# A change to a kernel

A Trainium2 kernel in Tile for eight cores. Each change is traced through the code before it is run; then its result is given, and at the end why.

## The inputs

From the reference program:

~~~python
D_MODEL = 1024
BATCH = 1
SEQ = 256
DEPTH = 1
CHUNK = 64
Q_BLOCK = 128
MIX_WIDTH = D_MODEL
FOX_HEAD_DIM = 64
FOX_WIDTH = MIX_WIDTH // 2
FOX_HEADS = FOX_WIDTH // FOX_HEAD_DIM
GLA_HEADS = 4
GLA_VAL_WIDTH = MIX_WIDTH - FOX_WIDTH
GLA_VAL_DIM = GLA_VAL_WIDTH // GLA_HEADS
GLA_KEY_WIDTH = GLA_VAL_WIDTH // 2
GLA_KEY_DIM = GLA_KEY_WIDTH // GLA_HEADS
GLA_GATE_RANK = 16
GLA_GATE_TAU = 16.0
N_EXPERTS = 32
TOP_K = 4
D_FF = D_MODEL
SWIGLU_LIMIT = 7.0
SWIGLU_ALPHA = 1.702
EPS = 1e-5
PROJ_SPLITS = (FOX_WIDTH, FOX_WIDTH, FOX_WIDTH, FOX_HEADS,
               GLA_KEY_WIDTH, GLA_KEY_WIDTH, GLA_VAL_WIDTH, GLA_GATE_RANK, GLA_VAL_WIDTH)
PROJ_WIDTH = sum(PROJ_SPLITS)
kernel_name = "hybrid_fox_gla_moe_block"
_drawn_inputs = setup_float32
def setup_float32(seed: int = 0) -> dict:
    key = jax.random.key(0)
    ks = jax.random.split(key, 20)
    f32 = jnp.float32
    nrm = lambda k, shape, s: jax.random.normal(k, shape, f32) * s
    return {
        "x": jax.random.normal(ks[0], (BATCH, SEQ, D_MODEL), f32),
        "norm1_g": 1.0 + nrm(ks[1], (DEPTH, D_MODEL), 0.02),
        "w_in": nrm(ks[2], (DEPTH, D_MODEL, PROJ_WIDTH), D_MODEL ** -0.5),
        "fox_f_bias": jnp.linspace(1.0, 5.0, FOX_HEADS, dtype=f32)[None] + nrm(ks[3], (DEPTH, FOX_HEADS), 0.1),
        "gla_gate_up": nrm(ks[4], (DEPTH, GLA_GATE_RANK, GLA_KEY_WIDTH), GLA_GATE_RANK ** -0.5),
        "gla_gate_bias": nrm(ks[5], (DEPTH, GLA_KEY_WIDTH), 0.1),
        "gla_norm_g": 1.0 + nrm(ks[6], (DEPTH, GLA_VAL_DIM), 0.02),
        "w_out": nrm(ks[7], (DEPTH, MIX_WIDTH, D_MODEL), MIX_WIDTH ** -0.5),
        "norm2_g": 1.0 + nrm(ks[8], (DEPTH, D_MODEL), 0.02),
        "router_w": nrm(ks[9], (DEPTH, D_MODEL, N_EXPERTS), D_MODEL ** -0.5),
        "router_b": nrm(ks[10], (DEPTH, N_EXPERTS), 0.01),
        "exp_w_in": nrm(ks[11], (DEPTH, N_EXPERTS, D_MODEL, 2 * D_FF), D_MODEL ** -0.5),
        "exp_b_in": nrm(ks[12], (DEPTH, N_EXPERTS, 2 * D_FF), 0.02),
        "exp_w_out": nrm(ks[13], (DEPTH, N_EXPERTS, D_FF, D_MODEL), D_FF ** -0.5),
        "exp_b_out": nrm(ks[14], (DEPTH, N_EXPERTS, D_MODEL), 0.02),
        "final_g": 1.0 + nrm(ks[15], (D_MODEL,), 0.02),
    }
def setup_float32(seed=0):
    import zlib
    import numpy as np
    out = dict(_drawn_inputs(seed))
    spreads = {}
    factors = {'exp_b_in': 5.509, 'exp_b_out': 6.386, 'final_g': 2.861}
    for name, (base, spread) in spreads.items():
        noise = np.random.default_rng([zlib.crc32(name.encode()), seed]).standard_normal(out[name].shape)
        drawn = base * np.exp(spread * noise) if base else spread * noise
        out[name] = __import__('jax').numpy.asarray(drawn.astype(out[name].dtype))
    for name, factor in factors.items():
        out[name] = (out[name] * factor).astype(out[name].dtype)
    return out
def setup_inputs():
    return {k: jnp.asarray(v).astype(jnp.bfloat16) for k, v in setup_float32(0).items()}
~~~

## The kernel

This version passes the check below.

~~~python
from contextlib import ExitStack
import concourse.bass as bass
from concourse import mybir
ALL = ("core_a", "core_b", "hbm")
BF = mybir.dt.bfloat16
F32 = mybir.dt.float32
HF = mybir.dt.float16
OP = mybir.AluOpType
AF = mybir.ActivationFunctionType
AX = mybir.AxisListType
RG = [list(range(8))]
EPS = 1e-5
CAP = 64
NEG = -1.0e30
DEPTH = 4
A2A = "R (S p) (g f) -> S (p g) R f"
AGP = "R (p g) f -> S (R p) (g f)"
PG = dict(p=16, g=8)
def input_shard_spec():
    return {
        "w_in": (None, ALL, None),
        "exp_w_in": (None, ALL, None, None),
        "exp_b_in": (None, ALL, None),
        "exp_w_out": (None, ALL, None, None),
        "exp_b_out": (None, ALL, None),
    }
def kernel(tc, ins, outs):
    nc = tc.nc
    V, A, G, PE, SP = nc.vector, nc.scalar, nc.gpsimd, nc.tensor, nc.sync
    ds = bass.ds
    out = outs[0]
    x = ins["x"]
    psp = SP.partition_id()
    pac = A.partition_id()
    pgp = G.partition_id()
    pdv = V.partition_id()
    def after(inst, prev, sync=False):
        cls = mybir.DependencyClass.Sync if sync else mybir.DependencyClass.NoSync
        tc.add_manual_dep(inst.ins, prev.ins.name,
                          mybir.DependencyInfo(cls, mybir.DependencyReason.DATA), reason="order")
    class Chain:
        def __init__(self):
            self.prev = None
        def __call__(self, inst):
            if self.prev is not None:
                after(inst, self.prev)
            self.prev = inst
            return inst
    peq, acq, dvq = Chain(), Chain(), Chain()
    with ExitStack() as stack:
        wp = stack.enter_context(tc.sbuf_pool(name="wring", bufs=1))
        sb = stack.enter_context(tc.sbuf_pool(name="keep", bufs=1))
        pp = stack.enter_context(tc.psum_pool(name="ps", bufs=8))
        mstack = ExitStack()
        mx = mstack.enter_context(tc.sbuf_pool(name="mix", bufs=1))
        def bank(dt=F32):
            return pp.tile([128, 512] if dt == F32 else [128, 1024], dt, tag="b", name="b")
        A.preload_act_table_set("natural_log_exp_and_others")
        wrow = mx.tile([128, 3096], BF, name="wrow")
        wdup = mx.tile([128, 8, 210], BF, name="wdup")
        W1 = mx.tile([128, 8, 192], BF, name="W1")
        W2 = mx.tile([128, 8, 128], BF, name="W2")
        W3 = mx.tile([128, 8, 210], BF, name="W3")
        X = [mx.tile([128, 1024], BF, name=f"X{a}") for a in range(2)]
        wi_ = ins["w_in"][0]
        SP.dma_start(out=wrow[:, 1536:3096], in_=wi_[:, 1536:3096])
        A.dma_start(out=wrow[:, 0:1536], in_=wi_[:, 0:1536])
        SP.dma_start(out=X[0][:], in_=x[0, 0:128, :])
        A.dma_start(out=X[1][:], in_=x[0, 128:256, :])
        d4 = wdup[:].rearrange("p (h t) f -> p h t f", t=2)
        def four(off):
            return wrow[:, off:off + 256].rearrange("p (h f) -> p h f", h=4).unsqueeze(2).to_broadcast([128, 4, 2, 64])
        V.tensor_copy(d4[:, :, :, 0:64], four(1544))
        V.tensor_copy(d4[:, :, :, 80:144], four(1800))
        rws = mx.tile([128, 32], BF, name="rws")
        rw = sb.tile([128, 8, 32], BF, name="rw")
        rwv = ins["router_w"][0].rearrange("(c g f) e -> c f g e", c=2, f=64)
        for c in range(2):
            A.dma_start(out=rws[c * 64:(c + 1) * 64, :].unsqueeze(1), in_=rwv[c, :, ds(pac, 1), :])
        gvs = wrow[:, 2056:2568].rearrange("p (h t f) -> p h t f", h=4, t=2)
        A.copy(d4[:, :, 0, 144:208], gvs[:, :, 1, :])
        A.copy(d4[:, :, 1, 144:208], gvs[:, :, 0, :])
        V.tensor_copy(wdup[:, :, 64:80], wrow[:, 2568:2584].unsqueeze(1).to_broadcast([128, 8, 16]))
        V.tensor_copy(wdup[:, :, 208:209], wrow[:, 1536:1544].unsqueeze(2))
        V.memset(wdup[:, :, 209:210], 0.0)
        with tc.collective(replica_groups=RG, shared_outs=[W1[:], W2[:], W3[:], rw[:]], sems=4) as cc:
            s1 = wrow[:, 0:1536].rearrange("p (s c) -> p s c", s=3)
            got = [cc.remote_dma_broadcast_einops(W1[:].rearrange("p r (s f) -> p r s f", s=3), s1, remote_sem=cc.sems[0],
                                                  rearrange="R p s (S f) -> S p R s f")]
            n3 = cc.remote_dma_broadcast_einops(W3[:], wdup[:].rearrange("p s f -> p (s f)"), remote_sem=cc.sems[2],
                                                rearrange="R p (S f) -> S p R f")
            n2 = 0
            for i, off in enumerate((2056, 2584)):
                n2 += cc.remote_dma_broadcast_einops(W2[:, :, i * 64:(i + 1) * 64], wrow[:, off:off + 512], remote_sem=cc.sems[1],
                                                     rearrange="R p (S f) -> S p R f")
            got += [n2, n3, cc.remote_dma_broadcast_einops(rw[:], rws[:], remote_sem=cc.sems[3], repeat="R p e -> S p R e")]
            for t, n, sm_ in zip((W1, W2, W3, rw), got, cc.sems):
                cc.wait_inc(sm_, n, acquire=[t[:]])
        wor = mx.tile([128, 1024], BF, name="wor")
        SP.dma_start(out=wor[0:64, :], in_=ins["w_out"][0, ds(psp * 64, 64), :])
        SP.dma_start(out=wor[64:128, :], in_=ins["w_out"][0, ds(psp * 64 + 512, 64), :])
        ident = sb.tile([128, 128], BF, name="ident")
        identf = sb.tile([128, 128], F32, name="identf")
        identh = sb.tile([128, 128], HF, name="identh")
        onesb = sb.tile([128, 128], BF, name="onesb")
        V.memset(onesb[:], 1.0)
        epst = sb.tile([128, 1], F32, name="epst")
        V.memset(epst[:], EPS)
        def sel(outap, inap, op, base, pattern, cm, fill=0.0):
            G.affine_select(out=outap, in_=inap, compare_op=op, fill=fill, base=base,
                            pattern=pattern, channel_multiplier=cm)
        sel(ident[:], onesb[:], OP.is_equal, 0, [[-1, 128]], 1)
        g1r = mx.tile([8, 128], BF, name="g1r")
        G.dma_start(out=g1r[:], in_=ins["norm1_g"][0].rearrange("(k p) -> k p", p=128))
        row = mx.tile([1, 65], BF, name="row")
        G.dma_start(out=row[:, 0:64], in_=ins["gla_norm_g"][0:1, ds((pgp % 2) * 64, 64)])
        G.dma_start(out=row[:, 64:65], in_=ins["fox_f_bias"][0:1, ds(pgp, 1)])
        gg = sb.tile([8, 2, 2, 64], BF, name="gg")
        for i, nm_ in enumerate((ins["norm2_g"][0], ins["final_g"])):
            G.dma_start(out=gg[:, i, :, :], in_=nm_.rearrange("(c g f) -> g c f", c=2, f=64))
        up = mx.tile([32, 64], BF, name="up")
        G.dma_start(out=up[0:16, :], in_=ins["gla_gate_up"][0, :, ds((pgp // 2) * 64, 64)])
        G.dma_start(out=up[16:17, :], in_=ins["gla_gate_bias"][0:1, ds((pgp // 2) * 64, 64)])
        V.tensor_copy(identh[:], ident[:])
        V.tensor_copy(identf[:], ident[:])
        nuinc = mx.tile([128, 256], BF, name="nuinc")
        V.memset(nuinc[:], -1.0)
        sel(nuinc[:, 0:128], nuinc[:, 0:128], OP.is_ge, 0, [[1, 128]], -1)
        m1 = mx.tile([128, 128], BF, name="m1")
        sel(m1[:], onesb[:], OP.is_gt, 0, [[-1, 128]], 1)
        m0 = mx.tile([128, 128], BF, name="m0")
        h0 = mx.tile([128, 128], BF, name="h0")
        V.memset(m0[64:128, :], 0.0)
        V.memset(h0[64:128, :], 0.0)
        V.memset(h0[0:64, :], 1.0)
        V.tensor_copy(m0[0:64, :], m1[0:64, :])
        negm = mx.tile([128, 128], BF, name="negm")
        V.memset(negm[:], 0.0)
        sel(negm[:], negm[:], OP.is_ge, 0, [[-1, 128]], 1, fill=NEG)
        glT = mx.tile([32, 256], HF, name="glT")
        V.memset(glT[:], 1.0)
        ustr = sb.tile([128, 128], BF, name="ustr")
        sel(ustr[:], onesb[:], OP.is_gt, 0, [[1, 128]], -1)
        iot = sb.tile([128, CAP], F32, name="iot")
        G.iota(iot[:], pattern=[[1, CAP]], base=1, channel_multiplier=0, allow_small_or_imprecise_dtypes=True)
        blk = sb.tile([128, 128], F32, name="blk")
        V.memset(blk[:], 1.0)
        bv = blk[:].rearrange("q (p g) -> q p g", g=8)
        sel(bv, bv, OP.is_ge, 0, [[-8, 16], [0, 8]], 1)
        sel(bv, bv, OP.is_ge, 7, [[8, 16], [0, 8]], -1)
        selb = sb.tile([128, 4, CAP], BF, name="selb")
        V.memset(selb[:], 1.0)
        sel(selb[:], selb[:], OP.is_equal, 0, [[-1, 4], [0, CAP]], 1)
        bi = sb.tile([128, 2048], BF, name="bi")
        V.memset(bi[:], 0.0)
        bo = sb.tile([128, 1024], BF, name="bo")
        V.memset(bo[:], 0.0)
        cT = sb.tile([128, 2, 128], HF, name="cT")
        V.memset(cT[:], 0.0)
        xo = sb.tile([128, 2, 2, 64], BF, name="xo")
        xov = x[0].rearrange("(a q) (c g f) -> a c q g f", a=2, c=2, f=64)
        for a in range(2):
            for c in range(2):
                G.dma_start(out=xo[:, a, c, :], in_=xov[a, c, ds(pgp * 16, 16), :, :])
        rb = sb.tile([32, 32], BF, name="rb")
        G.dma_start(out=rb[:], in_=ins["router_b"][0:1, :].to_broadcast([32, 32]))
        G.dma_start(out=bi[0:4, :], in_=ins["exp_b_in"][0])
        G.dma_start(out=bo[0:4, :], in_=ins["exp_b_out"][0])
        ss = mx.tile([128, 2], F32, name="ss")
        sq = mx.tile([128, 1024], BF, name="sq")
        r1 = mx.tile([128, 2], F32, name="r1")
        xn = [mx.tile([128, 1024], HF, name=f"xn{a}") for a in range(2)]
        g1p = bank(BF)
        PE.transpose(g1p[:, 0:8], g1r[:], ident[0:8, 0:8])
        g1T = mx.tile([128, 8], F32, name="g1T")
        V.tensor_copy(g1T[:], g1p[:, 0:8])
        xT = mx.tile([128, 8, 256], HF, name="xT")
        for a in range(2):
            A.activation(sq[:], X[a][:], AF.Square, accum_out=ss[:, a:a + 1])
            A.activation(r1[:, a:a + 1], ss[:, a:a + 1], AF.Ln, scale=1.0 / 1024, bias=epst[:, 0:1])
            A.activation(r1[:, a:a + 1], r1[:, a:a + 1], AF.Exp, scale=-0.5)
            V.tensor_scalar(xn[a][:], X[a][:], r1[:, a:a + 1], None, OP.mult)
            tp = bank(HF)
            for k in range(8):
                PE.transpose(tp[:, k * 128:(k + 1) * 128], xn[a][:, k * 128:(k + 1) * 128], identh[:])
            if a == 0:
                V.tensor_tensor(xT[:, :, 0:128], tp[:].rearrange("p (k t) -> p k t", k=8),
                                g1T[:].unsqueeze(2).to_broadcast([128, 8, 128]), OP.mult)
            else:
                for k in range(8):
                    A.activation(xT[:, k, 128:256], tp[:, k * 128:(k + 1) * 128], AF.Copy, scale=g1T[:, k:k + 1])
        pgt = bank()
        for k in range(8):
            PE.matmul(pgt[0:80, 0:256], W3[:, k, 0:80], xT[:, k, :], start=(k == 0), stop=(k == 7))
        gqT = mx.tile([64, 256], HF, name="gqT")
        V.tensor_copy(glT[0:16, :], pgt[64:80, 0:256])
        A.activation(gqT[:], pgt[0:64, 0:256], AF.Copy, scale=0.125)
        vv = mx.tile([128, 2, 64], HF, name="vv")
        gk = mx.tile([128, 2, 64], F32, name="gk")
        gv = mx.tile([128, 2, 128], HF, name="gv")
        go = mx.tile([128, 2, 64], F32, name="go")
        Z = mx.tile([128, 2, 65], F32, name="Z")
        prow = bank()
        PE.matmul(prow[:, 0:65], onesb[0:1, :], row[:], start=True, stop=True)
        ngf = mx.tile([128, 65], F32, name="ngf")
        V.tensor_copy(ngf[:], prow[:, 0:65])
        ng, fbf = ngf[:, 0:64], ngf[:, 64:65]
        pz = bank()
        for a in range(2):
            PE.matmul(pz[:, a * 64:(a + 1) * 64], glT[0:17, a * 128:(a + 1) * 128], up[0:17, :], start=True, stop=True)
        V.tensor_copy(Z[:, :, 0:64], pz[:, 0:128].rearrange("p (a c) -> p a c", a=2))
        pns = []
        for a in range(2):
            pn = bank()
            for k in range(8):
                xk = xT[:, k, a * 128:(a + 1) * 128]
                PE.matmul(pn[:, 0:129], xk, W3[:, k, 80:209], start=(k == 0), stop=False, skip_group_check=True)
                PE.matmul(pn[:, 129:193], xk, W1[:, k, 128:192], start=False, stop=False, skip_group_check=True)
                PE.matmul(pn[:, 193:321], xk, W2[:, k, :], start=False, stop=(k == 7), skip_group_check=True)
            V.tensor_scalar(Z[:, a, 64:65], pn[:, 128:129], fbf, None, OP.add)
            pns.append(pn)
        az = mx.tile([128, 2, 65], F32, name="az")
        ls = mx.tile([128, 2, 65], HF, name="ls")
        V.scalar_tensor_tensor(az[:], Z[:], -1.0, Z[:], OP.mult, OP.max)
        A.activation(az[:], az[:], AF.Exp, scale=-1.0)
        A.activation(az[:], az[:], AF.Ln, bias=1.0)
        V.scalar_tensor_tensor(ls[:], Z[:], 0.0, az[:], OP.min, OP.subtract)
        for a in range(2):
            pn = pns[a]
            V.tensor_copy(gk[:, a, :], pn[:, 0:64])
            V.tensor_copy(go[:, a, :], pn[:, 257:321])
            A.copy(gv[:, a, 0:64], pn[:, 193:257])
            A.copy(gv[:, a, 64:128], pn[:, 64:128])
            A.copy(vv[:, a, :], pn[:, 129:193])
        pqk = bank()
        for k in range(8):
            PE.matmul(pqk[:, 0:256], W1[:, k, 0:128], xT[:, k, :], start=(k == 0), stop=(k == 7))
        qT = mx.tile([64, 256], HF, name="qT")
        kT = mx.tile([64, 256], HF, name="kT")
        A.activation(qT[:], pqk[0:64, 0:256], AF.Copy, scale=0.125)
        V.tensor_copy(kT[:], pqk[64:128, 0:256])
        pk = bank()
        pkv = pk[:, 0:384].rearrange("p (i c) -> p i c", i=6)
        PE.matmul(pkv[:, 0:3, :], m1[:], ls[:, 0:1, 0:64].to_broadcast([128, 3, 64]), start=True, stop=False, skip_group_check=True)
        PE.matmul(pkv[:, 4, :], m1[:], ls[:, 1, 0:64], start=False, stop=False, skip_group_check=True)
        PE.matmul(pkv[:, 3:6:2, :], m0[:], ls[:, :, 0:64], start=False, stop=False, skip_group_check=True)
        PE.matmul(pkv[:, 1, :], h0[:], ls[:, 1, 0:64], start=False, stop=False, skip_group_check=True)
        PE.matmul(pkv[:, 2, :], onesb[:], ls[:, 1, 0:64], start=False, stop=True, skip_group_check=True)
        ek = mx.tile([128, 6, 64], F32, name="ek")
        A.activation(ek[:], pkv, AF.Exp, scale=1.0 / 16)
        kd = mx.tile([128, 6, 64], HF, name="kd")
        V.tensor_tensor(kd[:, 0:4, :], ek[:, 0:4, :], gk[:, 0:1, :].to_broadcast([128, 4, 64]), OP.mult)
        V.tensor_tensor(kd[:, 4:6, :], ek[:, 4:6, :], gk[:, 1:2, :].to_broadcast([128, 2, 64]), OP.mult)
        pr_ = mx.tile([128, 2, 256], F32, name="pr_")
        pb = mx.tile([128, 2, 256], HF, name="pb")
        sm = mx.tile([128, 2], F32, name="sm")
        nm = mx.tile([128, 2], F32, name="nm")
        sc = []
        for a in range(2):
            n = 128 * (a + 1)
            s_ = bank()
            PE.matmul(s_[:, 0:n], ls[:, 0, 64:65].to_broadcast([128, 128]), nuinc[:, 0:n], start=True, stop=False, skip_group_check=True)
            if a == 1:
                PE.matmul(s_[:, 128:256], ls[:, 1, 64:65].to_broadcast([128, 128]), nuinc[:, 0:128], start=False, stop=False, skip_group_check=True)
            PE.matmul(s_[:, a * 128:n], ident[:], negm[:], start=False, stop=False, skip_group_check=True)
            sc.append(s_)
        for a in range(2):
            n = 128 * (a + 1)
            s_ = sc[a]
            PE.matmul(s_[:, 0:n], qT[:, a * 128:(a + 1) * 128], kT[:, 0:n], start=False, stop=True, skip_group_check=True)
            V.tensor_reduce(nm[:, a:a + 1], s_[:, 0:n], AX.X, OP.max, negate=True)
            A.activation(pr_[:, a, 0:n], s_[:, 0:n], AF.Exp, bias=nm[:, a:a + 1], accum_out=sm[:, a:a + 1])
            V.reciprocal(sm[:, a:a + 1], sm[:, a:a + 1])
            V.tensor_scalar(pb[:, a, 0:n], pr_[:, a, 0:n], sm[:, a:a + 1], None, OP.mult)
        pst = bank()
        psv = pst[0:64, :].rearrange("p (j v) -> p j v", j=4)
        PE.matmul(psv[:, 1, :], kd[:, 0, :], gv[:, 0, :], start=True, stop=False, skip_group_check=True)
        PE.matmul(psv[:, 2, :], kd[:, 1, :], gv[:, 0, :], start=False, stop=False, skip_group_check=True)
        PE.matmul(psv[:, 3, :], kd[:, 2, :], gv[:, 0, :], start=False, stop=False, skip_group_check=True)
        PE.matmul(psv[:, 3, :], kd[:, 4, :], gv[:, 1, :], start=False, stop=False, skip_group_check=True)
        PE.matmul(psv[:, 0, :], kd[0:64, 3, :], gv[0:64, 0, :], start=False, stop=False, skip_group_check=True)
        PE.matmul(psv[:, 2, :], kd[0:64, 5, :], gv[0:64, 1, :], start=False, stop=True, skip_group_check=True)
        stb = mx.tile([64, 4, 128], HF, name="stb")
        V.tensor_copy(stb[:, 0:2, :], psv[:, 0:2, :])
        A.copy(stb[:, 2:4, :], psv[:, 2:4, :])
        po = bank()
        for j in range(4):
            a, h = j // 2, j % 2
            PE.matmul(po[h * 64:h * 64 + 64, a * 128:(a + 1) * 128], gqT[:, j * 64:(j + 1) * 64], stb[:, j, :],
                      start=True, stop=True)
        eg = mx.tile([128, 2, 64], F32, name="eg")
        G.tensor_scalar(eg[:], go[:], -80.0, None, OP.max)
        A.activation(eg[:], eg[:], AF.Exp, scale=-1.0)
        G.tensor_scalar(eg[:], eg[:], 1.0, None, OP.add)
        V.reciprocal(eg[:], eg[:])
        G.tensor_tensor(eg[:], eg[:], go[:], OP.mult)
        G.tensor_tensor(eg[:], eg[:], ng[:].unsqueeze(1).to_broadcast([128, 2, 64]), OP.mult)
        ptp = bank(HF)
        PE.transpose(ptp[:, 0:128], pb[:, 0, 0:128], identh[:])
        PE.transpose(ptp[:, 128:256], pb[:, 1, 0:128], identh[:])
        PE.transpose(ptp[:, 256:384], pb[:, 1, 128:256], identh[:])
        pT = mx.tile([128, 384], HF, name="pT")
        V.tensor_copy(pT[:], ptp[:, 0:384])
        feat = mx.tile([128, 256], HF, name="feat")
        pf = bank()
        PE.matmul(pf[0:64, 0:256], vv[:, 0, :], pT[:, 0:256], start=True, stop=False, skip_group_check=True)
        PE.matmul(pf[0:64, 128:256], vv[:, 1, :], pT[:, 256:384], start=False, stop=True, skip_group_check=True)
        A.copy(feat[0:64, :], pf[0:64, 0:256])
        so = mx.tile([128, 2], F32, name="so")
        for a in range(2):
            A.activation(sq[:, 0:128], po[:, a * 128:(a + 1) * 128], AF.Square, accum_out=so[:, a:a + 1])
        A.activation(so[:], so[:], AF.Ln, scale=1.0 / 128, bias=epst[:, 0:1])
        A.activation(so[:], so[:], AF.Exp, scale=-0.5)
        gl = mx.tile([128, 2, 64], HF, name="gl")
        ptg = bank(HF)
        for a in range(2):
            V.scalar_tensor_tensor(gl[:, a, :], po[:, a * 128:a * 128 + 64], so[:, a:a + 1], eg[:, a, :], OP.mult, OP.mult)
            PE.transpose(ptg[0:64, a * 128:(a + 1) * 128], gl[:, a, :], identh[:])
        V.tensor_copy(feat[64:128, :], ptg[0:64, 0:256])
        s8 = mx.tile([8, 16, 8], BF, name="s8")
        V.tensor_copy(s8[:], ident[0:8, 0:8].unsqueeze(1).to_broadcast([8, 16, 8]))
        pgg = bank()
        PE.matmul(pgg[:, 0:256], s8[:].rearrange("i p g -> i (p g)"), gg[:].rearrange("g i c f -> g (i c f)"), start=True, stop=True)
        ggt = sb.tile([128, 2, 2, 64], BF, name="ggt")
        V.tensor_copy(ggt[:], pgg[:, 0:256].rearrange("p (i c f) -> p i c f", i=2, c=2))
        g2t, gft = ggt[:, 0, :, :], ggt[:, 1, :, :]
        part = [sb.tile([128, 2, 512], HF, name=f"part{c}", tag=f"part{c}") for c in range(2)]
        recv = [sb.tile([128, 8, 2, 64], HF, name=f"recv{c}") for c in range(2)]
        with tc.collective(replica_groups=RG, shared_outs=[recv[0][:], recv[1][:]], sems=2) as cc:
            inc = [0, 0]
            for c in range(2):
                for a in range(2):
                    pw = bank()
                    PE.matmul(pw[:], feat[:, a * 128:(a + 1) * 128], wor[:, c * 512:(c + 1) * 512], start=True, stop=True)
                    V.tensor_copy(part[c][:, a, 0:256], pw[:, 0:256])
                    A.copy(part[c][:, a, 256:512], pw[:, 256:512])
                    inc[c] += cc.remote_dma_broadcast_einops(recv[c][:, :, a, :], part[c][:, a, :], remote_sem=cc.sems[c],
                                                             rearrange=A2A, sizes=PG)
            for c in range(2):
                cc.wait_inc(cc.sems[c], inc[c], acquire=[recv[c][:]])
        mstack.close()
        eb = stack.enter_context(tc.sbuf_pool(name="exp", bufs=1, reuse_waits="tile"))
        sq2 = eb.tile([128, 128], BF, name="sq2")
        hh = sb.tile([128, 2, 2, 64], F32, name="hh")
        s2 = sb.tile([128, 2], F32, name="s2")
        r2 = sb.tile([128, 2], F32, name="r2")
        n2f = sb.tile([128, 2, 2, 64], F32, name="n2f")
        n2b = sb.tile([128, 2, 2, 64], HF, name="n2b")
        N2 = [sb.tile([128, 1024], HF, name=f"N2_{a}") for a in range(2)]
        cmb = sb.tile([32, 32], F32, name="cmb")
        N2c = sb.tile([128, 2, 32], F32, name="N2c")
        nTh = sb.tile([128, 2, 128], HF, name="nTh")
        nTl = sb.tile([128, 2, 128], HF, name="nTl")
        def sum8(rc, dst, add):
            ph = bank()
            for r in range(8):
                PE.matmul(ph[:, 0:128], ident[:], rc[:, r, :, :], start=(r == 0), stop=(r == 7))
            V.tensor_tensor(dst, ph[:, 0:128].rearrange("p (a f) -> p a f", a=2), add, OP.add)
        with tc.collective(replica_groups=RG, shared_outs=[N2[0][:], N2[1][:], N2c[:]], sems=2) as cc:
            for c in range(2):
                sum8(recv[c], hh[:, :, c, :], xo[:, :, c, :])
            for a in range(2):
                A.activation(sq2[:], hh[:, a, :, :], AF.Square, accum_out=s2[:, a:a + 1])
            pb_ = bank()
            PE.matmul(pb_[:, 0:2], blk[:], s2[:], start=True, stop=True)
            A.activation(r2[:], pb_[:, 0:2], AF.Ln, scale=1.0 / 1024, bias=epst[:, 0:1])
            A.activation(r2[:], r2[:], AF.Exp, scale=-0.5)
            inc1 = 0
            pnt = bank()
            for a in range(2):
                V.scalar_tensor_tensor(n2f[:, a, :, :], hh[:, a, :, :], r2[:, a:a + 1], g2t, OP.mult, OP.mult)
                A.copy(n2b[:, a, :, :], n2f[:, a, :, :])
                for c in range(2):
                    inc1 += cc.remote_dma_broadcast_einops(N2[a][:, c * 512:(c + 1) * 512], n2b[:, a, c, :], remote_sem=cc.sems[0],
                                                           repeat=AGP, sizes=PG)
                PE.transpose(pnt[:, a * 128:(a + 1) * 128], n2f[:, a, :, :].rearrange("p c f -> p (c f)"), identf[:])
            pntv = pnt[:, 0:256].rearrange("p (a q) -> p a q", a=2)
            V.tensor_copy(nTh[:], pntv)
            V.tensor_tensor(nTl[:], pntv, nTh[:], OP.subtract)
            plg = bank()
            i = 0
            for t in (nTh, nTl):
                for g in range(8):
                    lv = t[:].rearrange("f a (p g) -> f g a p", g=8)[:, g, :, :]
                    PE.matmul(plg[0:32, 0:32], lv, rw[:, g, :], start=(i == 0), stop=(i == 15))
                    i += 1
            lg = sb.tile([32, 32], F32, name="lg")
            V.tensor_tensor(lg[:], plg[0:32, 0:32], rb[:], OP.add)
            m8 = sb.tile([32, 8], F32, name="m8")
            V.max(m8[:], lg[:])
            nmx = sb.tile([32, 1], F32, name="nmx")
            V.tensor_scalar(nmx[:], m8[:, 0:1], -1.0, None, OP.mult)
            ex = sb.tile([32, 32], F32, name="ex")
            lastexp = A.activation(ex[:], lg[:], AF.Exp, bias=nmx[:, 0:1])
            gs = sb.tile([32, 1], F32, name="gs")
            exm = sb.tile([32, 32], F32, name="exm")
            V.scalar_tensor_tensor(exm[:], lg[:], m8[:, 3:4], ex[:], OP.is_ge, OP.mult, accum_out=gs[:, 0:1])
            V.reciprocal(gs[:], gs[:])
            V.tensor_scalar(cmb[:], exm[:], gs[:, 0:1], None, OP.mult)
            inc2 = cc.remote_dma_broadcast_einops(N2c[:], cmb[:], remote_sem=cc.sems[1], repeat="R (a p) e -> S (R p) a e",
                                                  sizes=dict(p=16, a=2))
            cc.wait_inc(cc.sems[0], inc1, acquire=[N2[0][:], N2[1][:]])
            cc.wait_inc(cc.sems[1], inc2, acquire=[N2c[:]])
        silu_set = A.preload_act_table(AF.Silu)
        after(silu_set, lastexp)
        chunks = {}
        order = []
        for pr in range(2):
            for e in (2 * pr, 2 * pr + 1):
                order += [("i", e, k, 0) for k in range(8)]
            for q in range(4):
                order += [("o", pr, h, q) for h in range(2)]
        prev = []
        def issue(dst, src, free=False):
            d = SP.dma_start(out=dst, in_=src)
            if len(prev) >= DEPTH and not free:
                after(d, prev[-DEPTH], sync=True)
            prev.append(d)
            return d
        for key in order:
            kind, e, k, c = key
            t = wp.tile([128, 2048], BF, tag="w", name="w", bufs=29)
            if kind == "i":
                for hf in range(2):
                    issue(t[:, hf * 1024:(hf + 1) * 1024], ins["exp_w_in"][0, e, k * 128:(k + 1) * 128, hf * 1024:(hf + 1) * 1024])
            else:
                tv = t[:].rearrange("p (e j f) -> p e j f", e=2, j=4)
                nj = 2 if key == order[-1] else 4
                for j0 in range(0, 4, nj):
                    for i in range(2):
                        r0 = k * 512 + j0 * 128
                        src = ins["exp_w_out"][0, 2 * e + i, r0:r0 + nj * 128, c * 256:(c + 1) * 256].rearrange("(j p) f -> p j f", p=128)
                        d = issue(tv[:, i, j0:j0 + nj, :], src, free=(nj == 2 and i + j0 > 0))
                        if i == 0 and j0 == 0 and key == order[-2]:
                            gate = d
            chunks[key] = t
        cl = eb.tile([128, 2, 4], F32, name="cl")
        mk = eb.tile([128, 2, 4], HF, name="mk")
        nsel = N2c[:, :, ds(pdv * 4, 4)]
        V.tensor_scalar(mk[:], nsel, 0.0, None, OP.is_gt)
        V.tensor_copy(cl[:], nsel)
        ppos = bank()
        PE.matmul(ppos[:, 0:8], ustr[:], mk[:].rearrange("p a e -> p (a e)"), start=True, stop=False, skip_group_check=True)
        PE.matmul(ppos[:, 4:8], onesb[:], mk[:, 0, :], start=False, stop=True, skip_group_check=True)
        pos = eb.tile([128, 2, 4], F32, name="pos")
        V.scalar_tensor_tensor(pos[:], ppos[:, 0:8].rearrange("p (a e) -> p a e", a=2), 1.0, mk[:], OP.add, OP.mult)
        ovm = eb.tile([128, 8], HF, name="ovm")
        V.tensor_scalar(ovm[:], pos[:].rearrange("p a e -> p (a e)"), float(CAP), None, OP.is_gt)
        pov = bank()
        PE.matmul(pov[:, 0:8], onesb[:], ovm[:], start=True, stop=True)
        ovs = eb.tile([1, 1], F32, name="ovs")
        V.tensor_reduce(ovs[:], pov[0:1, 0:8], AX.X, OP.max)
        extra = eb.tile([128, 2, 1024], HF, name="extra")
        ovi = eb.tile([1, 1], mybir.dt.int32, name="ovi")
        V.tensor_scalar(ovi[:], ovs[:], 0.0, None, OP.is_gt)
        P = eb.tile([128, 2, 4, CAP], HF, name="P")
        Pg = eb.tile([128, 2, 4, CAP], HF, name="Pg")
        for a in range(2):
            V.tensor_tensor(P[:, a, :, :], iot[:].unsqueeze(1).to_broadcast([128, 4, CAP]),
                            pos[:, a, :].unsqueeze(2).to_broadcast([128, 4, CAP]), OP.is_equal)
        xg = eb.tile([128, 8, 4 * CAP], HF, name="xg")
        for kk in range(4):
            px = bank()
            for k2 in range(2):
                k = kk * 2 + k2
                for a in range(2):
                    PE.matmul(px[:, k2 * 256:(k2 + 1) * 256], N2[a][:, k * 128:(k + 1) * 128],
                              P[:, a, :, :].rearrange("p e s -> p (e s)"), start=(a == 0), stop=(a == 1))
            (V.tensor_copy if kk % 2 == 0 else A.copy)(xg[:, 2 * kk:2 * kk + 2, :], px[:].rearrange("p (k s) -> p k s", k=2))
        clb = eb.tile([128, 2, 4], HF, name="clb")
        PgT = eb.tile([128, 2, 256], HF, name="PgT")
        ysb = [[eb.tile([128, 256], HF, name=f"ysb{pr}{q}") for q in range(4)] for pr in range(2)]
        def gates():
            V.tensor_copy(clb[:], cl[:])
            for a in range(2):
                pgi = G.tensor_tensor(Pg[:, a, :, :], P[:, a, :, :], cl[:, a, :].unsqueeze(2).to_broadcast([128, 4, CAP]), OP.mult)
            after(G.memset(extra[:], 0.0), pgi)
            ptt = bank(HF)
            for pr in range(2):
                for a in range(2):
                    PE.transpose(ptt[:, pr * 256 + a * 128:pr * 256 + a * 128 + 128],
                                 Pg[:, a, 2 * pr:2 * pr + 2, :].rearrange("p e s -> p (e s)"), identh[:])
            V.tensor_copy(PgT[:], ptt[:, 0:512].rearrange("p (r t) -> p r t", r=2))
            pct = bank(HF)
            for a in range(2):
                PE.transpose(pct[0:4, a * 128:(a + 1) * 128], clb[:, a, :], identh[:])
            V.tensor_copy(cT[0:4, :, :], pct[0:4, 0:256].rearrange("p (a t) -> p a t", a=2))
        part2 = [[sb.tile([128, 512], HF, name=f"pt2{c}{a}") for a in range(2)] for c in range(2)]
        recv2 = [[sb.tile([128, 8, 64], HF, name=f"rc2{c}{a}") for a in range(2)] for c in range(2)]
        h2 = eb.tile([128, 2, 64], F32, name="h2")
        sq3 = eb.tile([128, 64], F32, name="sq3")
        hg = eb.tile([128, 2, 2, 64], F32, name="hg")
        s3 = eb.tile([128, 2, 2], F32, name="s3")
        r3 = eb.tile([128, 2], F32, name="r3")
        ob = [eb.tile([128, 2, 64], BF, name=f"ob{a}") for a in range(2)]
        def warm(t, n):
            for _ in range(n):
                peq(PE.matmul(t[:], ident[:], bo[:, 0:512], start=True, stop=True))
        def warm64(t, n):
            for _ in range(n):
                peq(PE.matmul(t[0:64, 0:256], ident[:, 0:64], bo[:, 0:256], start=True, stop=True))
        def gemm1(e, each=None):
            pg, pl = bank(), bank()
            def dst(m):
                return (pg if m < 8 else pl)[:, (m % 8) * 64:(m % 8) * 64 + 64]
            for m in range(16):
                peq(PE.matmul(dst(m), bi[:, m * 128:(m + 1) * 128], selb[:, e, :], start=(m % 8 == 0), stop=False, skip_group_check=True))
            for k in range(8):
                w = chunks[("i", e, k, 0)]
                for m in range(16):
                    peq(PE.matmul(dst(m), w[:, m * 128:(m + 1) * 128], xg[:, k, e * CAP:(e + 1) * CAP],
                                  start=False, stop=(k == 7), skip_group_check=True))
                if each is not None:
                    each(k)
            gm = eb.tile([128, 512], F32, name="gm", bufs=2)
            lm = eb.tile([128, 512], F32, name="lm", bufs=2)
            uu = eb.tile([128, 512], F32, name="uu", bufs=2)
            ac = eb.tile([128, 512], HF, name="ac", bufs=2)
            V.tensor_scalar(gm[:], pg[:], 7.0, None, OP.min)
            si = A.activation(uu[:], gm[:], AF.Silu, scale=1.702)
            V.tensor_scalar(lm[:], pl[:], 7.0, -7.0, OP.min, OP.max)
            V.scalar_tensor_tensor(ac[:], lm[:], 1.0, uu[:], OP.add, OP.mult)
            return ac, si
        def gemm2(pr, q, h, py, acts):
            w = chunks[("o", pr, h, q)][:].rearrange("p (e j f) -> p e j f", e=2, j=4)
            for jj in range(4):
                j = h * 4 + jj
                for i in range(2):
                    peq(PE.matmul(py[i * 64:i * 64 + 64, 0:256], acts[i][:, j * 64:(j + 1) * 64], w[:, i, jj, :],
                                  start=(j == 0), stop=(j == 7)))
        def overflow():
            gx = eb.tile([128, 2, 4], F32, name="gx")
            acf = eb.tile([128, 256], HF, name="acf")
            xTf = [sb.tile([128, 4, 256], HF, name=f"xTf{i}", tag=f"part{i}") for i in range(2)]
            actT = [sb.tile([128, 2, 256], HF, name=f"actT{i}", tag=f"fin{i // 2}{i % 2}") for i in range(4)]
            V.scalar_tensor_tensor(gx[:], pos[:], float(CAP), cl[:], OP.is_gt, OP.mult)
            for kk in range(4):
                px = bank()
                for k2 in range(2):
                    for a in range(2):
                        k = kk * 2 + k2
                        PE.matmul(px[:, k2 * 256 + a * 128:k2 * 256 + a * 128 + 128], N2[a][:, k * 128:(k + 1) * 128], identh[:], start=True, stop=True)
                V.tensor_copy(xTf[kk // 2][:, (kk % 2) * 2:(kk % 2) * 2 + 2, :], px[:].rearrange("p (k t) -> p k t", k=2))
            def wload2(src, off):
                t = eb.tile([128, 8, 256], BF, name="wf", bufs=2)
                G.dma_start(out=t[:], in_=src.rearrange("(k p) c -> p k c", p=128)[:, :, off:off + 256])
                return t
            for e in range(4):
                one = selb[:, e, 0:1].to_broadcast([128, 128])
                for sl in range(4):
                    o0, o1 = sl * 256, 1024 + sl * 256
                    wg, wl = wload2(ins["exp_w_in"][0, e], o0), wload2(ins["exp_w_in"][0, e], o1)
                    for a in range(2):
                        ph = bank()
                        PE.matmul(ph[:, 0:256], one, bi[:, o0:o0 + 256], start=True, stop=False, skip_group_check=True)
                        PE.matmul(ph[:, 256:512], one, bi[:, o1:o1 + 256], start=False, stop=False, skip_group_check=True)
                        for k in range(8):
                            xk = xTf[k // 4][:, k % 4, a * 128:(a + 1) * 128]
                            PE.matmul(ph[:, 0:256], xk, wg[:, k, :], start=False, stop=(k == 7), skip_group_check=True)
                            PE.matmul(ph[:, 256:512], xk, wl[:, k, :], start=False, stop=(k == 7), skip_group_check=True)
                        gm = eb.tile([128, 512], F32, name="gm", bufs=2)
                        lm = eb.tile([128, 512], F32, name="lm", bufs=2)
                        uu = eb.tile([128, 512], F32, name="uu", bufs=2)
                        V.tensor_scalar(gm[:, 0:256], ph[:, 0:256], 7.0, None, OP.min)
                        A.activation(uu[:, 0:256], gm[:, 0:256], AF.Silu, scale=1.702)
                        V.tensor_scalar(lm[:, 0:256], ph[:, 256:512], 7.0, -7.0, OP.min, OP.max)
                        V.scalar_tensor_tensor(acf[:], lm[:, 0:256], 1.0, uu[:, 0:256], OP.add, OP.mult)
                        pt = bank(HF)
                        for i in range(2):
                            PE.transpose(pt[:, i * 128:(i + 1) * 128], acf[:, i * 128:(i + 1) * 128], identh[:])
                        V.tensor_copy(actT[sl][:, :, a * 128:(a + 1) * 128], pt[:, 0:256].rearrange("p (i t) -> p i t", i=2))
                for q in range(4):
                    w2 = wload2(ins["exp_w_out"][0, e], q * 256)
                    for a in range(2):
                        py = bank()
                        for j in range(8):
                            PE.matmul(py[:, 0:256], actT[j // 2][:, j % 2, a * 128:(a + 1) * 128], w2[:, j, :], start=(j == 0), stop=(j == 7))
                        gm = eb.tile([128, 512], F32, name="gm", bufs=2)
                        V.tensor_scalar(gm[:, 0:256], py[:, 0:256], gx[:, a, e:e + 1], 1.0 / 1.702, OP.mult, OP.mult)
                        xs = extra[:, a, q * 256:(q + 1) * 256]
                        V.tensor_tensor(xs, xs, gm[:, 0:256], OP.add)
        acts = [gemm1(0)[0], gemm1(1)[0]]
        gates()
        ET = mybir.EngineType
        engs = (ET.PE, ET.Activation, ET.DVE, ET.Pool)
        flag = nc.values_load(ovi[0:1, 0:1], engines=engs, min_val=0, max_val=1)
        before = peq.prev
        for arm in tc.Switch({e: flag for e in engs}, 2):
            peq.prev = before
            if arm == 1:
                overflow()
            for q in range(4):
                py = bank()
                for h in range(2):
                    gemm2(0, q, h, py, acts)
                if q % 2 == 0:
                    V.tensor_scalar(ysb[0][q][:], py[:, 0:256], 1.0 / 1.702, None, OP.mult)
                else:
                    A.activation(ysb[0][q][:], py[:, 0:256], AF.Copy, scale=1.0 / 1.702)
        peq.prev = None
        fin = [[sb.tile([128, 512], BF, name=f"fin{a}{c}", tag=f"fin{a}{c}") for c in range(2)] for a in range(2)]
        with tc.collective(replica_groups=RG, shared_outs=[recv2[c][a][:] for c in range(2) for a in range(2)], sems=3) as cc:
            a2, _ = gemm1(2)
            pas, phs, pys = {}, [], []
            def each(k):
                if 3 < k:
                    c, a = (k - 4) // 2, k % 2
                    t = pas[c, a] = bank()
                    peq(PE.matmul(t[:], cT[:, a, :], bo[:, c * 512:(c + 1) * 512], start=True, stop=False, skip_group_check=True))
                    peq(PE.matmul(t[:], identh[:], extra[:, a, c * 512:(c + 1) * 512], start=False, stop=False, skip_group_check=True))
                    for q in range(2):
                        peq(PE.matmul(t[:, q * 256:(q + 1) * 256], PgT[:, 0, a * 128:(a + 1) * 128], ysb[0][2 * c + q][:],
                                      start=False, stop=False, skip_group_check=True))
                if k == 7:
                    for a in range(2):
                        phs.append(bank())
                        peq(PE.matmul(phs[a][:, 0:128], identf[:], hh[:, a, :, :], start=True, stop=False, skip_group_check=True))
                    pys.append(bank())
                    warm(pys[0], 2)
            a3, lastsilu = gemm1(3, each)
            acts = [a2, a3]
            sqs = A.preload_act_table_set("sqrt_and_others")
            after(sqs, lastsilu)
            def total(c):
                p0, p1 = (phs[a][:, c * 64:(c + 1) * 64] for a in range(2))
                for a in range(2):
                    for r in range(8):
                        peq(PE.matmul(phs[a][:, c * 64:(c + 1) * 64], identh[:], recv2[c][a][:, r, :], start=False, stop=(r == 7), skip_group_check=True))
                A.activation(sq2[:, 0:64], p0, AF.Square, accum_out=s3[:, c, 0:1])
                dvq(V.tensor_copy(h2[:, c, :], p1))
                dvq(V.scalar_tensor_tensor(sq3[:], h2[:, c, :], 1.0, h2[:, c, :], OP.mult, OP.mult, accum_out=s3[:, c, 1:2]))
                dvq(V.tensor_tensor(hg[:, 0, c, :], p0, gft[:, c, :], OP.mult))
                dvq(V.tensor_tensor(hg[:, 1, c, :], h2[:, c, :], gft[:, c, :], OP.mult))
            inc = [0, 0, 0]
            def combine(q):
                c, hs = q // 2, slice((q % 2) * 256, (q % 2) * 256 + 256)
                for a in range(2):
                    peq(PE.matmul(pas[c, a][:, hs], PgT[:, 1, a * 128:(a + 1) * 128], ysb[1][q][:], start=False, stop=True, skip_group_check=True))
                    (V.tensor_copy if a == 0 else A.copy)(part2[c][a][:, hs], pas[c, a][:, hs])
                    if q == 1:
                        after(G.tensor_copy(part2[0][a][0:1, 0:2], part2[0][a][0:1, 0:2]), gate, sync=True)
                    if q % 2 == 1:
                        inc[c + c * a] += cc.remote_dma_broadcast_einops(recv2[c][a][:], part2[c][a][:], remote_sem=cc.sems[c + c * a],
                                                                         rearrange=A2A, sizes=PG)
            for q in range(4):
                if q > 0:
                    pys.append(bank())
                py = pys[q]
                if q < 3:
                    warm64(py, 2)
                    gemm2(1, q, 0, py, acts)
                    if q > 0:
                        combine(q - 1)
                    gemm2(1, q, 1, py, acts)
                    V.tensor_scalar(ysb[1][q][:], py[:, 0:256], 1.0 / 1.702, None, OP.mult)
                else:
                    halves = [py, bank()]
                    warm64(py, 2)
                    def mm(h, i, j):
                        w = chunks[("o", 1, h, 3)][:].rearrange("p (e j f) -> p e j f", e=2, j=4)
                        for z in range(2):
                            peq(PE.matmul(halves[z][i * 64:i * 64 + 64, 0:128], acts[i][:, j * 64:(j + 1) * 64],
                                          w[:, i, j % 4, z * 128:(z + 1) * 128], start=(j == 0), stop=(j == 7)))
                    for j in range(4):
                        for i in range(2):
                            mm(0, i, j)
                    combine(2)
                    for j in (4, 6):
                        for i in range(2):
                            mm(1, i, j)
                            mm(1, i, j + 1)
                    V.tensor_scalar(ysb[1][3][:, 0:128], halves[0][:, 0:128], 1.0 / 1.702, None, OP.mult)
                    A.activation(ysb[1][3][:, 128:256], halves[1][:, 0:128], AF.Copy, scale=1.0 / 1.702)
            combine(3)
            cc.wait_inc(cc.sems[0], inc[0], acquire=[recv2[0][0][:], recv2[0][1][:]])
            total(0)
            for a in range(2):
                cc.wait_inc(cc.sems[1 + a], inc[1 + a], acquire=[recv2[1][a][:]])
        with tc.collective(replica_groups=RG, shared_outs=[fin[a][c][:] for a in range(2) for c in range(2)], sems=4) as cc:
            pb3 = bank()
            warm(pb3, 2)
            peq(PE.matmul(pb3[:, 0:2], blk[:], s3[:, 0, :], start=True, stop=False))
            total(1)
            peq(PE.matmul(pb3[:, 0:2], blk[:], s3[:, 1, :], start=False, stop=True))
            sr = A.activation(r3[:], pb3[:, 0:2], AF.Sqrt, scale=1.0 / 1024, bias=epst[:, 0:1])
            after(sr, sqs)
            V.reciprocal(r3[:], r3[:])
            V.tensor_scalar(ob[0][:], hg[:, 0, :, :], r3[:, 0:1], None, OP.mult)
            A.activation(ob[1][:], hg[:, 1, :, :], AF.Copy, scale=r3[:, 1:2])
            pieces = [(a, c) for a in range(2) for c in range(2)]
            got = [cc.remote_dma_broadcast_einops(fin[a][c][:], ob[a][:, c, :], remote_sem=cc.sems[n], repeat=AGP, sizes=PG)
                   for n, (a, c) in enumerate(pieces)]
            for n, (a, c) in enumerate(pieces):
                cc.wait_inc(cc.sems[n], got[n], acquire=[fin[a][c][:]])
                (SP if n % 2 == 0 else A).dma_start(out=out[0, a * 128:(a + 1) * 128, c * 512:(c + 1) * 512], in_=fin[a][c][:])
~~~

## The check

Each version is built for the chip and then run in the instruction-level simulator with its race detector on. The run must end, and the outputs must be finite and agree with the reference within bounds. A version can fail by a data race, a semaphore race, a deadlock, NaN or inf, wrong values, a read of memory that it has not written, or a refusal by the build. The simulator fills memory that was never written with NaN and refuses most reads of bytes that still belong to an earlier tile. Tile gives a tile its slot at its first write; tiles of one tag take their slots in the order in which the code first writes them, while other ready work may be reordered; a deadlock over slots is found when the kernel is built.

## Change 1, to the kernel above

~~~diff
--- before.py
+++ after.py
@@ -1,4 +1,5 @@
 from contextlib import ExitStack
+from itertools import cycle
 import concourse.bass as bass
 from concourse import mybir
 ALL = ("core_a", "core_b", "hbm")
@@ -499,19 +500,25 @@
         def warm64(t, n):
             for _ in range(n):
                 peq(PE.matmul(t[0:64, 0:256], ident[:, 0:64], bo[:, 0:256], start=True, stop=True))
-        def gemm1(e, each=None):
-            pg, pl = bank(), bank()
+        def gemm1_part(e, st, ks, each=None):
+            if not st:
+                st += [bank(), bank()]
             def dst(m):
-                return (pg if m < 8 else pl)[:, (m % 8) * 64:(m % 8) * 64 + 64]
-            for m in range(16):
-                peq(PE.matmul(dst(m), bi[:, m * 128:(m + 1) * 128], selb[:, e, :], start=(m % 8 == 0), stop=False, skip_group_check=True))
-            for k in range(8):
+                return st[m // 8][:, (m % 8) * 64:(m % 8) * 64 + 64]
+            if ks[0] == 0:
+                for m in range(16):
+                    peq(PE.matmul(dst(m), bi[:, m * 128:(m + 1) * 128], selb[:, e, :], start=(m % 8 == 0), stop=False, skip_group_check=True))
+            for k in ks:
                 w = chunks[("i", e, k, 0)]
                 for m in range(16):
                     peq(PE.matmul(dst(m), w[:, m * 128:(m + 1) * 128], xg[:, k, e * CAP:(e + 1) * CAP],
                                   start=False, stop=(k == 7), skip_group_check=True))
                 if each is not None:
                     each(k)
+        def gemm1(e, each=None, st=None, ks=range(8)):
+            st = [] if st is None else st
+            gemm1_part(e, st, ks, each)
+            pg, pl = st
             gm = eb.tile([128, 512], F32, name="gm", bufs=2)
             lm = eb.tile([128, 512], F32, name="lm", bufs=2)
             uu = eb.tile([128, 512], F32, name="uu", bufs=2)
@@ -528,14 +535,14 @@
                 for i in range(2):
                     peq(PE.matmul(py[i * 64:i * 64 + 64, 0:256], acts[i][:, j * 64:(j + 1) * 64], w[:, i, jj, :],
                                   start=(j == 0), stop=(j == 7)))
-        def overflow():
+        def overflow(fb, hb):
             gx = eb.tile([128, 2, 4], F32, name="gx")
             acf = eb.tile([128, 256], HF, name="acf")
             xTf = [sb.tile([128, 4, 256], HF, name=f"xTf{i}", tag=f"part{i}") for i in range(2)]
             actT = [sb.tile([128, 2, 256], HF, name=f"actT{i}", tag=f"fin{i // 2}{i % 2}") for i in range(4)]
             V.scalar_tensor_tensor(gx[:], pos[:], float(CAP), cl[:], OP.is_gt, OP.mult)
             for kk in range(4):
-                px = bank()
+                px = next(fb)
                 for k2 in range(2):
                     for a in range(2):
                         k = kk * 2 + k2
@@ -551,7 +558,7 @@
                     o0, o1 = sl * 256, 1024 + sl * 256
                     wg, wl = wload2(ins["exp_w_in"][0, e], o0), wload2(ins["exp_w_in"][0, e], o1)
                     for a in range(2):
-                        ph = bank()
+                        ph = next(fb)
                         PE.matmul(ph[:, 0:256], one, bi[:, o0:o0 + 256], start=True, stop=False, skip_group_check=True)
                         PE.matmul(ph[:, 256:512], one, bi[:, o1:o1 + 256], start=False, stop=False, skip_group_check=True)
                         for k in range(8):
@@ -565,14 +572,14 @@
                         A.activation(uu[:, 0:256], gm[:, 0:256], AF.Silu, scale=1.702)
                         V.tensor_scalar(lm[:, 0:256], ph[:, 256:512], 7.0, -7.0, OP.min, OP.max)
                         V.scalar_tensor_tensor(acf[:], lm[:, 0:256], 1.0, uu[:, 0:256], OP.add, OP.mult)
-                        pt = bank(HF)
+                        pt = hb
                         for i in range(2):
                             PE.transpose(pt[:, i * 128:(i + 1) * 128], acf[:, i * 128:(i + 1) * 128], identh[:])
                         V.tensor_copy(actT[sl][:, :, a * 128:(a + 1) * 128], pt[:, 0:256].rearrange("p (i t) -> p i t", i=2))
                 for q in range(4):
                     w2 = wload2(ins["exp_w_out"][0, e], q * 256)
                     for a in range(2):
-                        py = bank()
+                        py = next(fb)
                         for j in range(8):
                             PE.matmul(py[:, 0:256], actT[j // 2][:, j % 2, a * 128:(a + 1) * 128], w2[:, j, :], start=(j == 0), stop=(j == 7))
                         gm = eb.tile([128, 512], F32, name="gm", bufs=2)
@@ -581,16 +588,20 @@
                         V.tensor_tensor(xs, xs, gm[:, 0:256], OP.add)
         acts = [gemm1(0)[0], gemm1(1)[0]]
         gates()
+        st2 = []
+        gemm1_part(2, st2, range(2))
         ET = mybir.EngineType
         engs = (ET.PE, ET.Activation, ET.DVE, ET.Pool)
         flag = nc.values_load(ovi[0:1, 0:1], engines=engs, min_val=0, max_val=1)
         before = peq.prev
+        abanks, hbank = [bank() for _ in range(4)], bank(HF)
         for arm in tc.Switch({e: flag for e in engs}, 2):
             peq.prev = before
+            banks = cycle(abanks)
             if arm == 1:
-                overflow()
+                overflow(banks, hbank)
             for q in range(4):
-                py = bank()
+                py = next(banks)
                 for h in range(2):
                     gemm2(0, q, h, py, acts)
                 if q % 2 == 0:
@@ -600,7 +611,7 @@
         peq.prev = None
         fin = [[sb.tile([128, 512], BF, name=f"fin{a}{c}", tag=f"fin{a}{c}") for c in range(2)] for a in range(2)]
         with tc.collective(replica_groups=RG, shared_outs=[recv2[c][a][:] for c in range(2) for a in range(2)], sems=3) as cc:
-            a2, _ = gemm1(2)
+            a2, _ = gemm1(2, st=st2, ks=range(2, 8))
             pas, phs, pys = {}, [], []
             def each(k):
                 if 3 < k:
~~~

### Trace

1. Hunks in order.
 - `cycle` is imported.
 - `gemm1` is split. `gemm1_part(e, st, ks, each)` draws two banks of tag `b` into `st` if it is empty, writes the bias matmuls when `ks[0] == 0`, then runs the k loop. `gemm1` calls it, unpacks `pg, pl = st`, and keeps the activation part.
 - `overflow(fb, hb)` takes its float banks by `next(fb)` and its fp16 bank as `hb`.
 - Before the Switch, `gemm1_part(2, st2, range(2))` runs expert 2 for k = 0, 1. `abanks` (four) and `hbank` (one) are made, and each arm starts a fresh `cycle(abanks)`.
 - After the Switch, `gemm1(2, st=st2, ks=range(2, 8))` finishes expert 2.

2. Does the split keep expert 2's sum whole? First part: `st2` is empty, so `st += [bank(), bank()]` fills the caller's list in place. `ks[0] == 0`, so 16 bias matmuls run with `start=(m % 8 == 0)`. That gives one start per bank, at m = 0 and m = 8, with the other columns landing on cleared bits. Then come k = 0 and k = 1, 16 matmuls each, all `start=False`. Second part: `st` has two entries, so no new bank is drawn; `ks[0]` is 2, so no second bias and no second clear. k = 2 to 7 follow, with `stop=True` at 7. The total is one bias and eight k steps. Experts 0, 1 and 3 pass `st=None` and `range(8)`, and run as before. `dst(m)` picks `st[0]` for m = 0..7 and `st[1]` for 8..15, columns 0 to 511. The arithmetic is unchanged.

3. Can a matmul in the Switch disturb the half-built sum? The Trainium skill on PSUM says a `first_mm` matmul clears bits over the whole 2 KiB bank in the quadrants written, and that bits persist otherwise. Expert 2's two banks stay live, because their readers `V.tensor_scalar(gm[:], pg[:], ...)` and `lm` come after the Switch. The arms write only `abanks` and `hbank`, which are other live tiles and so have other banks. No start touches expert 2's columns.

4. Are there enough banks? `bufs=8`. At the Switch, `ppos`, `pov`, the `px` banks, `pg`/`pl` of experts 0 and 1, `ptt` and `pct` all have their last readers earlier in the code. Those readers (VectorE or ScalarE copies) do not depend on the Switch. Live: 2 for `st2`, 4 for `abanks`, 1 for `hbank`, so 7 of 8. `abanks` are first written in arm 0 at q = 0..3, `hbank` in arm 1 by the transposes. The order asks for no eighth bank that is held by a later reader.

5. After the Switch: could the later banks jam? The arms' banks have no accessor after it. Expert 3 draws 2; `each` draws four `pas` at k = 4..7 and two `phs` at k = 7; with expert 3 that is 8. At k = 4, expert 2's pair may still be held, but its readers depend on expert 2's finished matmuls and on no later bank. `pys[0]` is a ninth bank: its `warm` matmul is chained behind expert 3's k = 7 matmuls, whose readers `gm` and `lm` free a bank without needing `warm`. No cycle forms.

6. Does reuse of one tile in a ring of four make a race? In `overflow`, `px` takes 4 draws, then each expert takes 4 × 2 `ph` and 4 × 2 `py`, so 16; total 4 + 64 = 68, and q = 0 lands on `abanks[0]` again. Each new use writes a bank that VectorE read four draws earlier. These are accesses to one tile, so the write waits on the read by tile history. `hbank` is written by two transposes and read by one `tensor_copy` into `actT` each trip; the next trip's transpose waits on that copy in the same way. Every use starts with `start=True` in its columns: `px` columns are separate closed products, `ph` starts at column 0 and the second half lands on cleared bits, and `py` starts at j = 0. In `gemm2` the two i halves sit on partitions 0-63 and 64-127, different quadrants, so their starts are independent.

7. Is a tile first written in one arm and again in the other sound? If arm 1 runs, arm 0's writes never happened, yet `abanks` took their slots there. The same form is met by `ysb[0][q]`, created before the Switch, written in both arms and read after it, so the builder already orders a tile's first write in either arm. `abanks` differ in using slots with recent previous owners; those owners' readers lie before the Switch in code. The printed lines do not show how slot waits are carried into arm 1, which leaves a residue of doubt but no shown fault. No arm reads a bank before writing it: `hbank` is never touched in arm 0, and nothing after the Switch reads either.

8. Are the early weights there? The `w` ring has 29 slots. The order is 16 `i` chunks, 8 `o` chunks, then `("i", 2, 0..7)`. `("i", 2, 0, 0)` and `("i", 2, 1, 0)` are the 25th and 26th, filled without waiting on any release. The 30th to 48th reuse slots freed by readers; the final three need at most the `o` chunks read in the arms, while the 25th and 26th are now freed sooner. Expert 2's k = 2..7 are the 27th to 32nd, needing three slots from expert 0, read before the Switch. The early matmuls need nothing behind the Switch.

9. Queue order: `before = peq.prev` is now expert 2's k = 1, m = 15 matmul, so each arm's `gemm2` follows it on TensorE. `peq.prev = None` afterwards drops that edge for k = 2, but both parts write the same tiles, whose write-after-write order Tile keeps. `acts` holds both `ac` slots through the arms; expert 2's `ac` is first written after the Switch, as its activation did not move. SBUF does not grow, and operands and engines are those of the old lines.

10. Weighing: the sum, bank count, weight ring and ring reuse all close. The riskiest new access is arm 1's write of `abanks`, whose first write in code is in arm 0; it is met by tile history and the two-arm writes of `ysb[0][q]`. The forecast is that the version passes, with the slot waits across arms as the remaining doubt.

Verdict before the run: it passes the check (chance of passing: 75 in 100).

### Result

The version passed the check.

## Why change 1 passed

A near version deadlocked:

~~~text
concourse.bass_interp.DeadlockException: Deadlock detected!
Tile b_1174 (needed by I-1173, BassTileSwitchBlock from kernel.py::596) is waiting for a slot of tag 'b' (without tag= or offset=, a tile's tag is its name) of pool 'ps' (bufs=8); only 2 of that tag's slots are held (by b_1110, b_1111), but this control-flow block can't start until as many are free as its body uses.
If the tiles on a line above must be live at the same time, raise bufs= for their tag or give some of them another tag.
Core 0, ins I-2897, InstTensorScalarPtr from kernel.py::525 deadlocked waiting for instruction I-2717, InstTensorScalarPtr from kernel.py::585 to start in instruction I-2897
[cut]
~~~

From that version to this one (the hunks that bear on the fault; one other is left out):

~~~diff
--- before.py
+++ after.py
@@ -535,5 +536,5 @@
                     peq(PE.matmul(py[i * 64:i * 64 + 64, 0:256], acts[i][:, j * 64:(j + 1) * 64], w[:, i, jj, :],
                                   start=(j == 0), stop=(j == 7)))
-        def overflow():
+        def overflow(fb, hb):
             gx = eb.tile([128, 2, 4], F32, name="gx")
             acf = eb.tile([128, 256], HF, name="acf")
@@ -542,5 +543,5 @@
             V.scalar_tensor_tensor(gx[:], pos[:], float(CAP), cl[:], OP.is_gt, OP.mult)
             for kk in range(4):
-                px = bank()
+                px = next(fb)
                 for k2 in range(2):
                     for a in range(2):
@@ -558,5 +559,5 @@
                     wg, wl = wload2(ins["exp_w_in"][0, e], o0), wload2(ins["exp_w_in"][0, e], o1)
                     for a in range(2):
-                        ph = bank()
+                        ph = next(fb)
                         PE.matmul(ph[:, 0:256], one, bi[:, o0:o0 + 256], start=True, stop=False, skip_group_check=True)
                         PE.matmul(ph[:, 256:512], one, bi[:, o1:o1 + 256], start=False, stop=False, skip_group_check=True)
@@ -572,5 +573,5 @@
                         V.tensor_scalar(lm[:, 0:256], ph[:, 256:512], 7.0, -7.0, OP.min, OP.max)
                         V.scalar_tensor_tensor(acf[:], lm[:, 0:256], 1.0, uu[:, 0:256], OP.add, OP.mult)
-                        pt = bank(HF)
+                        pt = hb
                         for i in range(2):
                             PE.transpose(pt[:, i * 128:(i + 1) * 128], acf[:, i * 128:(i + 1) * 128], identh[:])
@@ -579,5 +580,5 @@
                     w2 = wload2(ins["exp_w_out"][0, e], q * 256)
                     for a in range(2):
-                        py = bank()
+                        py = next(fb)
                         for j in range(8):
                             PE.matmul(py[:, 0:256], actT[j // 2][:, j % 2, a * 128:(a + 1) * 128], w2[:, j, :], start=(j == 0), stop=(j == 7))
@@ -594,10 +595,12 @@
         flag = nc.values_load(ovi[0:1, 0:1], engines=engs, min_val=0, max_val=1)
         before = peq.prev
+        abanks, hbank = [bank() for _ in range(4)], bank(HF)
         for arm in tc.Switch({e: flag for e in engs}, 2):
             peq.prev = before
+            banks = cycle(abanks)
             if arm == 1:
-                overflow()
+                overflow(banks, hbank)
             for q in range(4):
-                py = bank()
+                py = next(banks)
                 for h in range(2):
                     gemm2(0, q, h, py, acts)
~~~

The place most likely to break is the Switch. Expert 2's two banks (`st2`) are written before it and read only after it, by `gm` and `lm` in `gemm1`. The deciding rule comes from the near version's message: a control-flow block cannot start until as many slots of the tag are free as its body uses.

In the near version each `px`, `ph`, `pt` and `py` was a new `bank()` inside the body, 104 calls in arm 1. Only `b_1110` and `b_1111` were held: expert 2's pair, the only banks written before the Switch whose readers come after it. So six of eight were free and the body evidently needed more. I-2897 comes from line 525, which by the hunk headers is `V.tensor_scalar(gm[:], pg[:], 7.0, None, OP.min)` in `gemm1`, the line that reads the pair's first bank. It waited for I-2717 from line 585, a `gm` write in `overflow`. That instruction sat inside the Switch, which waited for the pair: a cycle.

Here `abanks, hbank = [bank() for _ in range(4)], bank(HF)` limits the body to five tiles, reused through `next(fb)`, `next(banks)` and `pt = hb`. With expert 2's pair that makes 7 of 8.

The held sum also survives. Only m = 0 and m = 8 use `start=True`, the second part skips the bias because `ks[0]` is 2, and the arms write other banks. The Trainium skill on PSUM confines a start's clearing to its own bank.

On a chip. No chip run of this version is shown, and a pass in the simulator leaves that open.

The trace in hindsight. The forecast was right. Step 4 decided it: two held banks, four `abanks` and one `hbank` make 7 of 8. Steps 2 and 3 close the split sum. No step that the verdict rests on is false. One detail of step 4 is wrong: it calls the banks' readers copies, while `ppos` is read by a `scalar_tensor_tensor`, `pov` by a `tensor_reduce` and `pg`/`pl` by `tensor_scalar`; they are still VectorE reads placed before the Switch, so the count stands. Recounted: 4 + 4 × 16 = 68 float draws, so q = 0 returns to `abanks[0]`; expert 2's k = 2 to 7 are chunks 27 to 32. Step 4 did not state that the block's whole demand must be free before it starts, yet its count satisfies that rule. Step 7 left open how slot waits reach arm 1; the pass settles that for this build and for the simulated run, while any arm the inputs did not select was not run.

To carry over. When a tile is kept live across a Switch, add its slots to all the slots of that tag the body uses, since the block waits for them before starting; drawing a few tiles before the block and reusing them in the arms bounds that demand.
